# A change to a kernel

A Trainium2 kernel in raw Bass. Each change is traced through the code before it is run; then its result is given, and at the end why.

## The inputs

From the reference program:

~~~python
D_MODEL = 1024
BATCH = 1
SEQ = 512
DEPTH = 2
N_EVEN = (DEPTH + 1) // 2
N_ODD = DEPTH // 2
NORM_EPS = 1e-6
F32 = jnp.float32
GLA_HEADS = 4
GLA_DK = D_MODEL // 16
GLA_DV = D_MODEL // 8
GLA_RANK = 16
GLA_TAU = 16.0
GLA_CHUNK = 64
GLA_SIZES = (GLA_HEADS * GLA_DK, GLA_HEADS * GLA_DK, GLA_HEADS * GLA_DV, GLA_HEADS * GLA_DV, GLA_RANK)
GLA_COLS = 2 * GLA_HEADS * GLA_DK + 2 * GLA_HEADS * GLA_DV + GLA_RANK
RWKV_HEADS = 8
RWKV_N = 64
RWKV_WIDTH = RWKV_HEADS * RWKV_N
RWKV_LORA_W = 64
RWKV_LORA_A = 64
RWKV_LORA_G = 128
RWKV_CHUNK = 16
RWKV_DECAY_SCALE = 0.6065306597126334
RWKV_GN_EPS = RWKV_N * 1e-5
RWKV_L2_EPS = 1e-12
RWKV_SIZES = (RWKV_WIDTH, RWKV_LORA_W, RWKV_WIDTH, RWKV_WIDTH, RWKV_LORA_A, RWKV_LORA_G)
RWKV_COLS = 3 * RWKV_WIDTH + RWKV_LORA_W + RWKV_LORA_A + RWKV_LORA_G
AB_COLS = GLA_COLS + RWKV_COLS
LRU_WIDTH = D_MODEL // 2
LRU_BLOCKS = 4
LRU_BLOCK = LRU_WIDTH // LRU_BLOCKS
LRU_C = 8.0
LRU_CONV = 4
MLSTM_HEADS = 4
MLSTM_CONV = 4
def setup_inputs(seed=0):
    out = dict(first_inputs(seed))
    for name, value in second_inputs(seed + 1).items():
        if name != "x":
            out[name + "_2"] = value
    return out
def setup_inputs(seed=0):
    import zlib
    import numpy as np
    out = dict(_drawn_inputs(seed))
    spreads = {}
    factors = {'mem_norm_g': 7.102,
     'gla_norm_g': 3.429,
     'rwkv_k_k': 8.0,
     'rwkv_k_a': 3.467,
     'rwkv_ln_g': 4.212,
     'rwkv_ln_b': 2.939,
     'lru_gate_b': 8.0,
     'mlstm_conv_b': 3.911,
     'mlstm_norm_g': 5.795,
     'norm_xattn_g': 8.0,
     'mla_q_a_norm_2': 4.958,
     'mla_kv_a_norm_2': 2.924,
     'mla_q_norm_2': 5.066,
     'mla_k_norm_2': 5.043}
    for name, (base, spread) in spreads.items():
        noise = np.random.default_rng([zlib.crc32(name.encode()), seed]).standard_normal(out[name].shape)
        drawn = base * np.exp(spread * noise) if base else spread * noise
        out[name] = jnp.asarray(drawn.astype(out[name].dtype))
    for name, factor in factors.items():
        out[name] = (out[name] * factor).astype(out[name].dtype)
    return out
~~~

## The kernel

This version passes the check below. Parts that the changes do not touch are left out, as marked.

~~~python
from contextlib import ExitStack
import itertools
import numpy as np
import concourse.bass as bass
from concourse import mybir
F32 = mybir.dt.float32
F32R = mybir.dt.float32r
ALU = mybir.AluOpType
ACT = mybir.ActivationFunctionType
AXX = mybir.AxisListType.X
P = 128
T = 512
# ... lines 13 to 15 left out
NRAW = 3
# ... lines 17 to 56 left out
CON, NCON = spans(CONSTS)
# ... lines 58 to 95 left out
NEVER = (None, 0)
class Sig:
    def __init__(self, sem):
        self.sem, self.n, self.total, self.at, self.counted = sem, 0, 0, {}, False
    def up(self, *event, by=1):
        self.n += by
        self.total = max(self.total, self.n)
        self.at[event] = self.n
        return self.sem, by
    def mark(self, *event):
        self.at[event] = self.n
    def of(self, *event):
        if self.counted:
            return self.sem, self.at[event]
        return self.sem, 1
    def begin(self):
        self.n, self.counted = 0, True
    def own(self):
        return self.sem, self.n
    def end(self):
        return self.sem, self.total
class Stage:
    def __init__(self, name, sem):
        self.name = name
        self.P, self.V, self.A, self.G = (Sig(sem(f"{name}_done_{q}")) for q in ("tensor", "vector", "scalar", "gpsimd"))
# ... lines 121 to 128 left out
class Eng:
    def __init__(self, e):
        self.e, self.passed, self.lnexp = e, {}, False
    def wait_ge(self, *events):
        for sem, v in events:
            if v and self.passed.get(sem.name, 0) < v:
                self.e.wait_ge(sem, v)
                self.passed[sem.name] = v
    def mm(self, out, lhsT, rhs, start=True, stop=True):
        return self.e.matmul(out, lhsT, rhs, start=start, stop=stop, skip_group_check=True)
    def tr(self, out, in_, ident):
        return self.e.transpose(out, in_, ident)
    def tables(self, f):
# ... lines 142 to 144 left out
        elif f not in (ACT.Ln, ACT.Exp, ACT.Square, ACT.Copy):
            self.lnexp = False
    def act(self, out, in_, f, bias=0.0, scale=1.0, acc=None):
        return self.e.activation(out, in_, f, bias=bias, scale=scale, accum_out=acc)
    def copy(self, out, in_, scale=1.0):
        return self.e.activation(out, in_, ACT.Copy, scale=scale)
    def cp(self, out, in_):
        return self.e.tensor_copy(out, in_)
    def tt(self, out, a, b, op):
        return self.e.tensor_tensor(out, a, b, op)
    def ts(self, out, a, s1, s2=None, op0=ALU.mult, op1=None):
        if op1 is None:
            return self.e.tensor_scalar(out, a, s1, None, op0)
        return self.e.tensor_scalar(out, a, s1, s2, op0, op1)
    def stt(self, out, a, s, b, op0, op1):
        return self.e.scalar_tensor_tensor(out=out, in0=a, scalar=s, in1=b, op0=op0, op1=op1)
# ... lines 161 to 170 left out
    def dma(self, out, in_):
        return self.e.dma_start(out, in_)
class Src:
    def __init__(self, hi, lo):
        self.hi, self.lo = hi, lo
class Banks:
    def __init__(self, aps):
        self.aps, self.where, self.before, self.freed, self.stage = aps, {}, {}, {}, ""
        self.begin()
# ... lines 180 to 182 left out
        self.turn, self.latest = {}, [None] * len(self.aps)
    def take(self, *key, of=range(8)):
        n = self.turn.get(of, 0)
        self.turn[of] = n + 1
        b = of[n % len(of)]
        full = self.name(key)
        self.where[full], self.before[full], self.latest[b] = b, self.latest[b], full
        return self.aps[b]
    def empty(self, *key):
        return self.freed.get(self.before[self.name(key)], NEVER)
    def ap(self, *key):
        return self.aps[self.where.get(self.name(key), 0)]
class Unit:
    def __init__(self, hi, lo, kts, cols):
        self.kts = kts
        self.hi, self.lo = (t[:, 0:kts * cols].rearrange("p (k n) -> p k n", k=kts) for t in (hi, lo))
class Weights:
    def __init__(self, raw, hi, lo, landed, made_hi, made_lo):
        self.raw, self.hi, self.lo = raw, hi, lo
        self.landed, self.made_hi, self.made_lo = landed, made_hi, made_lo
        self.units, self.number, self.used, self.stage = [], {}, {}, ""
# ... lines 204 to 207 left out
    def take(self, name, parts, cols):
        n = self.n
        self.n += 1
        kts = -(-parts[0][0].shape[0] // P)
# ... lines 212 to 214 left out
        return Unit(self.hi[n % NSPL], self.lo[n % NSPL], kts, cols)
    def ready(self, name):
        return self.made_lo.of(self.number[self.stage, name])
    def pieces(self, n):
        parts, cols, kts = self.units[n]
        raw = self.raw[n % NRAW][:, 0:kts * cols].rearrange("p (k n) -> p k n", k=kts)
# ... lines 221 to 227 stand in the diff
    def halves(self, n):
        parts, cols, kts = self.units[n]
        raw, hi, lo = (t[:, 0:kts * cols].rearrange("p (k n) -> p k n", k=kts)
                       for t in (self.raw[n % NRAW], self.hi[n % NSPL], self.lo[n % NSPL]))
        rows = parts[0][0].shape[0]
        full = rows // P
        if full:
            yield raw[:, 0:full, :], hi[:, 0:full, :], lo[:, 0:full, :]
        if rows % P:
            s = slice(0, rows % P)
            yield raw[s, full:full + 1, :], hi[s, full:full + 1, :], lo[s, full:full + 1, :]
    def load(self, sp):
# ... lines 240 to 248 stand in the diff
            act.wait_ge(self.landed[n % NRAW].of(n), self.used.get(n - NSPL, NEVER))
            *first, final = self.halves(n)
            for raw, hi, _ in first:
                act.copy(hi, raw)
            if n in self.folded:
                parts, maker, tile = self.folded[n]
                act.wait_ge(maker.of("sums", tile))
                act.copy(final[1], final[0]).then_inc(*self.made_hi.up("quarters", n))
                for sums, hi, _ in parts[:-1]:
                    act.copy(hi, sums)
                act.copy(parts[-1][1], parts[-1][0]).then_inc(*self.made_hi.up(n))
            else:
                act.copy(final[1], final[0]).then_inc(*self.made_hi.up(n))
            self.n_hi += 1
    def rest(self, dve, name, ahead=NSPL):
        while self.n_lo < min(len(self.units), self.number.get((self.stage, name), 0) + ahead):
            n = self.n_lo
            dve.wait_ge(self.made_hi.of("quarters", n) if n in self.folded else self.made_hi.of(n))
# ... lines 267 to 281 left out
    for _ in range(n):
# ... lines 283 to 289 left out
def build(nc, D, phases):
    ctx = ExitStack()
    with ctx:
# ... lines 293 to 296 left out
        def sem(name):
            return ctx.enter_context(nc.semaphore(name))
        ps = Banks([ctx.enter_context(nc.psum_tensor(f"ps{i}", [P, 512], F32))[:, :] for i in range(8)])
        kvd = nc.dram_tensor("kv_scratch", (2, P, 4096), F32, kind="Internal").ap()
        kept = nc.dram_tensor("mem_scratch", (P, 4096), F32R, kind="Internal").ap()
# ... lines 302 to 304 left out
        xf = nc.alloc_sbuf_tensor_at("xf", [P, 8 * T], F32, offset=x0)[:, :]
        xl = nc.alloc_sbuf_tensor_at("xl", [P, 8 * T], F32, offset=x0 + 32 * T)[:, :]
# ... lines 307 to 313 stand in the diff
        par = sb("par", NVEC)
        sml = sb("sml", 72)
# ... lines 316 to 320 left out
        def h(k):
            return hT[:, k * T:(k + 1) * T]
        X8 = [Src(xhi[:, k * T:(k + 1) * T], xlo[:, k * T:(k + 1) * T]) for k in range(8)]
# ... lines 324 to 359 left out
        def con(name, stage, c0=0, n=None):
# ... lines 361 to 363 left out
        def mm3(pe, out, u, k, c0, c1, src, start, stop, rows=P):
# ... lines 365 to 368 left out
        def fm_units(name, n, parts, wide=256):
            out = []
            for b0 in range(0, n, wide):
                bn = min(wide, n - b0)
                ps_ = [(a[:, max(0, b0 - o):min(a.shape[1], b0 + bn - o)], max(0, o - b0))
                       for a, o in parts if o < b0 + bn and o + a.shape[1] > b0]
# ... lines 375 to 393 stand in the diff
                                if early and i == raw - 1:
                                    S.P.mark("norm", "read", k)
                        if early and i == raw - 1 and k < u.kts - 1:
                            i_.then_inc(*up(S.P, "norm", "read", k))
                        if fine and k < u.kts - 1:
# ... lines 399 to 404 left out
        def tm_tensor(pe, S, units, src, made, of=range(8), by_tiles=False):
# ... lines 406 to 432 left out
        def add_tensor(pe, S, units, src, rows, made, of=range(8), by_tiles=False):
# ... lines 434 to 454 left out
        def add_vector(dve, S, units, carry=None):
# ... lines 456 to 466 left out
        def add_scalar(act, S, units, carry=None):
# ... lines 468 to 474 left out
        def rstd_scalar(act, S, bank, rows, N, F, eps, out, event):
            act.tables(ACT.Ln)
            act.act(out, bank[0:rows, 0:N], ACT.Ln, bias=eps_of(eps)[0:rows, :], scale=1.0 / F).then_inc(*up(S.A))
            act.wait_ge(S.A.own())
            return act.act(out, out, ACT.Exp, scale=-0.5)
        class Norm:
            def __init__(self, S, name, src, dst, gcol, F, N=T, before=tuple, ready=None, dfree=None):
                self.S, self.name, self.src, self.dst, self.gcol, self.F, self.N = S, name, src, dst, gcol, F, N
                self.sq, self.rs = [al(N), al(N)], al(N)
                self.before, self.ready, self.dfree = before, ready, dfree
            def made(self, k):
                return self.S.V.of(self.name, "lo" if isinstance(self.dst[k], Src) else "out", k)
            def tensor(self, pe, of=range(8)):
                S, N, nm = self.S, self.N, self.name
# ... lines 489 to 496 left out
            def scalar(self, act):
                S, N, nm = self.S, self.N, self.name
# ... lines 499 to 529 left out
            def low(self, dve, k):
                S, nm, d = self.S, self.name, self.dst[k]
                dve.wait_ge(S.A.of(nm, "hi", k), S.V.of(nm, "product", k))
                dve.tt(d.lo, self.sq[k % 2], d.hi.bitcast(F32), ALU.subtract).then_inc(*up(S.V, nm, "lo", k))
        class Carry:
            def __init__(self, S, name, i):
                self.S, self.name, self.i = S, name, i
                self.acc, *self.sq = (arena[:, NORM_AT + n * T:NORM_AT + (n + 1) * T] for n in range(3))
            def begin(self, dve):
                pass
            def gain(self, k):
                return par_col(self.name, self.i, k)
            def made(self, k):
                return self.S.V.of("raw_lo", k)
# ... lines 544 to 550 left out
            def vector(self, dve, k):
                S = self.S
                dve.wait_ge(S.A.of("raw_hi", k), S.V.own())
                dve.stt(X8[k].lo, h(k), self.gain(k), X8[k].hi.bitcast(F32), ALU.mult, ALU.subtract).then_inc(
                    *up(S.V, "raw_lo", k))
# ... lines 556 to 561 left out
        class Fresh:
            def __init__(self, S, carry):
                self.S, self.carry = S, carry
                self.rs = arena[:, NORM_AT + 3 * T:NORM_AT + 4 * T]
                self.mid = (4, 5)
            def raw(self, k):
                return self.carry.made(k)
            def made(self, k):
                return self.S.V.of("norm", "lo", k)
            def root(self):
                return self.S.A.of("norm", "root")
            def sum(self, pe, of=range(8)):
                S, C = self.S, self.carry
# ... lines 575 to 578 left out
            def scalar(self, act, midway):
                S, C = self.S, self.carry
# ... lines 581 to 583 left out
                for k in range(8):
                    if k == self.mid[0]:
                        midway()
                    act.wait_ge(S.V.of("norm", "product", k), S.P.of("norm", "read", k))
                    act.copy(X8[k].hi, C.sq[k % 2]).then_inc(*up(S.A, "norm", "hi", k))
            def vector(self, dve, midway):
                S, C = self.S, self.carry
                dve.wait_ge(self.root())
                for k in range(8):
# ... lines 593 to 595 left out
                    dve.stt(C.sq[k % 2], h(k), C.gain(k), self.rs, ALU.mult, ALU.mult).then_inc(
                        *up(S.V, "norm", "product", k))
                    if k:
                        self.low(dve, k - 1)
                self.low(dve, 7)
            def low(self, dve, k):
                S = self.S
# ... lines 603 to 608 stand in the diff
        def setup():
            S = Stage("setup", sem)
# ... lines 611 to 616 stand in the diff
                for i in range(4):
                    sp.dma(xt[:, i, :], D["x"][i * P:(i + 1) * P, :]).then_inc(*l_x[i].up("x", by=16))
            def gpsimd(pool):
                pool.zero(ident)
                pool.zero(ones, 1.0)
                for v in EPS:
                    pool.zero(eps_of(v), v)
                pool.e.memset(sml[:, 59:60], 0.0).then_inc(*up(S.G, "cleared"))
                pool.wait_ge(S.G.own())
                pool.e.affine_select(out=ident, in_=ident, compare_op=ALU.not_equal, fill=1.0, base=0,
                                     pattern=[[-1, P]], channel_multiplier=1).then_inc(*up(S.G, "ident"))
# ... lines 628 to 634 stand in the diff
                for i in range(4):
                    pe.wait_ge(l_x[i].of("x"))
                    for k in range(8):
                        i_ = pe.tr(bs[k][:, i * P:(i + 1) * P], xt[:, i, k * P:(k + 1) * P], ident)
# ... lines 639 to 658 stand in the diff
        class Memory:
            def __init__(self, S, l, src, st, made, of):
                self.S, self.src, self.st, self.made, self.of = S, src, st, made, of
                self.sent = [landing(f"kv{l}_sent0"), landing(f"kv{l}_sent1")]
                wkv = D["xattn_wkv"][l]
                self.keys = fm_units(f"key{l}", 1024, [(wkv[:, 0:1024], 0)])
# ... lines 665 to 672 left out
            def vector(self, dve):
                for unit, _, _ in self.out:
                    W.rest(dve, unit)
                    yield
# ... lines 677 to 684 left out
            def gpsimd(self, pool):
                for n, (_, _, dst) in enumerate(self.out):
                    pool.wait_ge(self.S.A.of("kv", n))
                    pool.dma(dst, self.st[n % 2][:, 0:256]).then_inc(*self.sent[n % 2].up("sent", n, by=16))
                    yield
            def ends(self):
                return [s.end() for s in self.sent]
        def xattn(l, before, prev, nxt, memory):
# ... lines 693 to 699 left out
            units = fm_units("q", 1024, [(D["xattn_wq"][l], 0)])
# ... lines 701 to 704 left out
            def tensor(pe):
# ... lines 706 to 718 left out
                def squares():
# ... lines 720 to 885 left out
            def gpsimd(pool):
                pool.wait_ge(*ends(), *memory.ends())
                pool.dma(kv, kvd[l]).then_inc(*l_kv.up("x", by=16))
                carry.gpsimd(pool)
            return S, tensor, vector, scalar, gpsimd, None
        class FreshKept(Fresh):
            def __init__(self, S, carry, kept):
                super().__init__(S, carry)
                self.kept = kept
# ... lines 895 to 915 left out
            def low(self, dve, k):
                S = self.S
                dve.wait_ge(S.A.of("norm", "hi", k), S.V.of("norm", "product", k))
                dve.tt(X8[k].lo, self.kept[:, k, :], X8[k].hi.bitcast(F32), ALU.subtract).then_inc(
                    *up(S.V, "norm", "lo", k))
# ... lines 921 to 1082 left out
                def made(name, x, y, op):
                    dve.wait_ge(S.V.own())
                    dve.tt(tq[name][0], x, y, op).then_inc(*up(S.V, name, "sum"))
                def low(name):
                    x, hi, lo = tq[name]
                    dve.wait_ge(S.A.of(name))
                    dve.tt(lo, x, hi.bitcast(F32), ALU.subtract).then_inc(*up(S.V, name))
# ... lines 1090 to 1169 left out
                def high(name):
                    x, hi, lo = tq[name]
                    act.wait_ge(S.V.of(name, "sum"))
                    act.copy(hi, x).then_inc(*up(S.A, name))
# ... lines 1174 to 1242 left out
            def gpsimd(pool):
                pool.wait_ge(*ends())
                carry.gpsimd(pool)
            return S, tensor, vector, scalar, gpsimd, None
        def folded(stage, w_u, w_g, w_down, ends, prev, nxt):
# ... lines 1248 to 1364 left out
            def vector(dve):
# ... lines 1366 to 1371 left out
                def low(name):
                    x, hi, lo = tq[name]
                    dve.wait_ge(S.A.of(name))
                    dve.tt(lo, x, hi.bitcast(F32), ALU.subtract).then_inc(*up(S.V, name))
                def up_tile(n):
                    W.rest(dve, ("up", n))
                    y, g = tb[n % 2], gb[n % 2]
                    if n >= FIRST:
                        finish(n - 1)
                        for name, dst, half in (("b", y, slice(0, H)), ("c", y, slice(H, T)), ("d", g, slice(0, H)),
                                                ("a", g, slice(H, T))):
                            made = {"b": "p2", "c": "c12", "d": "p4", "a": "u3"}[name]
# ... lines 1384 to 1436 left out
            def scalar(act):
# ... lines 1438 to 1441 left out
                def high(name):
                    x, hi, lo = tq[name]
                    act.wait_ge(S.V.of(name, "sum"))
                    act.copy(hi, x).then_inc(*up(S.A, name))
# ... lines 1446 to 1488 left out
            def gpsimd(pool):
                pool.wait_ge(*ends())
                pool.wait_ge(S.V.of("t4"))
                for n in range(FIRST, nt):
# ... lines 1493 to 1496 left out
                    pool.wait_ge(W.landed[m % NRAW].of(m), W.made_lo.of(m - 2))
# ... lines 1498 to 1503 left out
                if carry:
                    carry.gpsimd(pool)
# ... lines 1506 to 1512 stand in the diff
            seg, seg_src, l_seg = con("seg", "gla")
            mi, mi_src, l_mi = con("m64i", "gla")
            qk, vT, g, alr = al(2048), al(2048), al(2048), al(T)
            mt = arena[:, at[0]:at[0] + 2048].rearrange("p (i c) -> p i c", i=2)
            la, t1, ep, *ke = (al(T) for _ in range(5))
# ... lines 1518 to 1523 left out
            u_qk = fm_units("qk", 512, [(Wi[:, 0:512], 0)])
            u_v = [(("v", "unit", n), [(Wi[n * 512:n * 512 + 512, 512:1024], 0)], 512) for n in range(2)]
            u_g = fm_units("g", 512, [(Wi[:, 1024:1536], 0)])
# ... lines 1527 to 1531 left out
            memory = Memory(S, 0, mem, sent, lambda k: S.V.of("mem_lo", k), range(6, 8))
            S.l_kept = landing("mem_kept")
            of = (0, 1, 2, 3, 4, 5)
            def heads():
                return ((("s", 0),), (("s", 1),), (("o", 0),), (("s", 2), ("o", 1)), (("sum", 0),), (("s", 3), ("o", 2)),
                        (("sum", 1),), (("o", 3),), (("sum", 2),), (("sum", 3),))
            def tensor(pe):
                def run(stream):
                    for _ in stream:
# ... lines 1541 to 1547 stand in the diff
                    pe.wait_ge(S.V.of("ke", p), ps.empty("ke", p))
                    for i in range(4):
                        i_ = pe.tr(b[:, i * P:(i + 1) * P], ke[p][:, i * P:(i + 1) * P], ident)
# ... lines 1551 to 1562 left out
                def part(what, hd):
# ... lines 1564 to 1577 left out
                            i_ = pe.mm(b[:, c * 64:(c + 1) * 64], SS[p][r0:r0 + 64, c * P:(c + 1) * P],
                                       q[r0:r0 + 64, c * 64:(c + 1) * 64], False, c == 7)
                    else:
# ... lines 1581 to 1590 stand in the diff
                    i_.then_inc(*up(S.P, "turn", k))
                bs = [ps.take("v", i, of=(0, 1, 2, 3)) for i in range(4)]
                for n, (name, parts, bn) in enumerate(u_v):
                    u = W.take(name, parts, bn)
                    for i in range(4):
                        c = slice(i * P, (i + 1) * P)
                        pe.wait_ge(W.ready(name), ps.empty("v", i))
                        for k in range(4):
                            x = X8[4 * n + k]
                            pe.wait_ge(norm.made(4 * n + k))
# ... lines 1601 to 1608 left out
                    if not n:
                        i_.then_inc(*up(S.P, "v", "first", unit=name))
                gates = fm_tensor(pe, S, u_g, X8, norm.made, of=(4, 5, 6, 7))
                for p in range(2):
                    next(gates)
                    turn(p)
                    next(gates)
                    updates(p)
                blocks = memory.tensor(pe)
                for parts in heads():
                    next(blocks)
# ... lines 1620 to 1639 stand in the diff
                            ALU.mult, ALU.subtract).then_inc(*up(S.V, "mem_lo", k, frees=("turn", k)))
                W.rest(dve, u_v[0][0])
                dve.wait_ge(l_seg.of("x"), l_mi.of("x"))
                def decay(p):
                    q, k, e = qk[:, p * T:(p + 1) * T], qk[:, (2 + p) * T:(3 + p) * T], ke[p]
                    dve.wait_ge(S.P.of("la", p), S.A.of("em", 0) if p else NEVER, S.V.own())
                    dve.ts(la, ps.ap("la", p), par_col("gla_b_alpha", 0, p), None, ALU.add).then_inc(
                        *up(S.V, frees=("la", p)))
                    dve.wait_ge(S.V.own())
                    dve.stt(t1, la, -1.0, la, ALU.mult, ALU.max).then_inc(*up(S.V, "abs", p))
                    dve.ts(e, la, 0.0, None, ALU.min).then_inc(*up(S.V))
                    dve.wait_ge(S.A.of("qk", 2 + p))
                    dve.tt(k, k, norm.rs, ALU.mult).then_inc(*up(S.V))
                    dve.wait_ge(S.A.of("log1p", p), S.V.own())
                    dve.tt(la, e, t1, ALU.subtract).then_inc(*up(S.V))
                    dve.wait_ge(S.V.own())
                    dve.scan(la, seg, la, 0.0, ALU.mult, ALU.add).then_inc(*up(S.V, "decay", p))
                    dve.wait_ge(S.A.of("ep", p))
                    dve.stt(q, q, 0.125, ep, ALU.mult, ALU.mult).then_inc(*up(S.V))
                    dve.wait_ge(S.A.of("em", p))
                    dve.tt(k, k, t1, ALU.mult).then_inc(*up(S.V))
                    dve.cp(EL[p], chunks(ep)[:, :, 63]).then_inc(*up(S.V))
                    dve.wait_ge(S.V.own())
                    dve.tt(chunks(e), chunks(k), over(EL[p], 64), ALU.mult).then_inc(*up(S.V, "ke", p))
                def states(p):
                    s = SS[p]
                    dve.wait_ge(S.A.of("U", p, 1))
                    dve.cp(s[:, P:2 * P], U[:, 0:P]).then_inc(*up(S.V))
# ... lines 1668 to 1671 left out
                def part(what, hd):
# ... lines 1673 to 1676 left out
                    elif what == "sum":
                        o = oss[hd % 2]
# ... lines 1679 to 1700 stand in the diff
                    pass
                for _ in add_vector(dve, S, out):
                    pass
# ... lines 1704 to 1723 stand in the diff
                        *up(S.A, "mem_hi", k))
                W.round(act, u_v[0][0])
                def decay(p):
                    act.wait_ge(S.V.of("abs", p))
                    act.tables(ACT.Exp)
                    act.act(t1, t1, ACT.Exp, scale=-1.0).then_inc(*up(S.A))
                    act.wait_ge(S.A.own())
                    act.act(t1, t1, ACT.Ln, bias=1.0).then_inc(*up(S.A, "log1p", p))
                    act.wait_ge(S.V.of("decay", p), S.V.of("ke", 0) if p else NEVER)
                    act.act(ep, la, ACT.Exp, scale=1.0 / 16).then_inc(*up(S.A, "ep", p))
                    act.wait_ge(S.A.own())
                    act.act(t1, la, ACT.Exp, scale=-1.0 / 16).then_inc(*up(S.A, "em", p))
                decay(0)
                W.round(act, u_v[1][0])
# ... lines 1738 to 1758 stand in the diff
                        act.act(sqs[hd % 2], ps.ap("o", hd), ACT.Square).then_inc(*up(S.A, "square", hd))
                    elif what == "sum":
# ... lines 1761 to 1773 stand in the diff
                    pass
            def early(pool):
                pool.dma(mt, D["mem"].rearrange("(i p) c -> p i c", p=P)).then_inc(*l_mem.up("x", by=16))
            set_up.early = early
            def gpsimd(pool):
                pool.wait_ge(*ends())
                pool.dma(wal, wal_src).then_inc(*l_wal.up("x", by=16))
                pool.dma(seg, seg_src).then_inc(*l_seg.up("x", by=16))
                pool.dma(mi, mi_src).then_inc(*l_mi.up("x", by=16))
                pool.wait_ge(S.A.of("mem_hi", 7), S.V.of("mem_lo", 7))
                pool.dma(kept, split[:, 0:4096]).then_inc(*S.l_kept.up("x", by=16))
# ... lines 1785 to 1788 left out
        def rwkv(ends, nxt, l_kept):
            S = Stage("rwkv", sem)
# ... lines 1791 to 1821 left out
            ready = lambda k: NEVER
# ... lines 1823 to 1836 left out
            def streams(q, features, heads, tail, project, first, blocks, last):
# ... lines 1838 to 1845 left out
                def dense():
                    units = itertools.chain(project(q, 0), project(q, 1), project(q, 2), project(q, 3), first(q), blocks(q))
# ... lines 1848 to 2345 left out
            S = Stage("mix1", sem)
# ... lines 2347 to 2786 left out
            def gain(self, k):
                return self.gains[:, k:k + 1]
            def first_gain(self, k):
                return par_col(*self.first, k)
            def scalar(self, act, k, done):
                act.wait_ge(self.S.V.of("gains"))
                super().scalar(act, k, done)
                act.act(self.sq_b[k % 2], h(k), ACT.Square, scale=self.first_gain(k)).then_inc(*up(self.S.A, "square_b", k))
# ... lines 2795 to 2802 left out
            def root(self):
                return self.S.V.of("norm", "roots")
# ... lines 2805 to 2832 left out
        def even(ends, prev, nxt):
            S = Stage("even", sem)
# ... lines 2835 to 2890 left out
            def tensor(pe):
                def run(stream):
                    for _ in stream:
                        pass
# ... lines 2895 to 2907 left out
                values = tm_tensor(pe, S, u_v, X8, norm.raw, of=(4, 5, 6, 7, 0, 1, 2, 3), by_tiles=True)
# ... lines 2909 to 3110 left out
                def low(g):
                    dve.wait_ge(S.A.of("mix", g), S.V.of("product", g))
                    dve.tt(mixA[g].lo, om[g % 2], mixA[g].hi.bitcast(F32), ALU.subtract).then_inc(*up(S.V, "mix", g))
# ... lines 3114 to 3233 left out
                def root(name, F, r):
                    act.wait_ge(S.P.of("nsum", name), S.V.of("stream", 7))
                    rstd_scalar(act, S, ps.ap(name), P, T, F, 1e-6, r, None).then_inc(*up(S.A, name, frees=(name,)))
# ... lines 3237 to 3351 left out
        def odd(ends, prev, nxt):
            S = Stage("retention", sem)
# ... lines 3354 to 3383 left out
                def run(stream):
                    for _ in stream:
                        pass
# ... lines 3387 to 3443 left out
            def vector(dve):
# ... lines 3445 to 3466 left out
                def gate(hd, d):
# ... lines 3468 to 3527 left out
            def scalar(act):
# ... lines 3529 to 3535 left out
                def root(hd):
                    act.wait_ge(S.P.of("sum", hd))
                    rstd_scalar(act, S, ps.ap("sum", hd), P, T, 512, 1e-6, rs, None).then_inc(
                        *up(S.A, "root", hd, frees=("sum", hd)))
# ... lines 3540 to 3592 left out
            def gpsimd(pool):
# ... lines 3594 to 3596 left out
                c0 = CON["dec"][0]
# ... lines 3598 to 3606 left out
        def output(ends):
            S = Stage("output", sem)
# ... lines 3609 to 3636 left out
        first = setup()
# ... lines 3638 to 3654 left out
        then(lambda S: folded("swiglu0", D["ffn_w_gate_2"][0], D["ffn_w_up_2"][0], D["ffn_w_down_2"][0],
                              S.ends, S.carry, lambda S: Carry(S, "norm_mix_2", 1)))
        then(lambda S: odd(S.ends, S.carry, ("norm_ffn_2", 1)))
        then(lambda S: folded("swiglu1", D["ffn_w_gate_2"][1], D["ffn_w_up_2"][1], D["ffn_w_down_2"][1],
                              S.ends, S.carry, None))
# ... lines 3660 to 3666 stand in the diff
                ps.turn[range(8)] = TURN[S.name]
                tensor(pe)
# ... lines 3669 to 3718 left out
def lay_vecs(inp):
    mu = inp["rwkv_mu"][0]
    own = {
        "mu_r": mu[0:512], "mu_k": mu[576:1088], "mu_v": mu[1088:1600],
        "mu_wa": np.concatenate([mu[512:576], mu[1600:1664]]), "mu_g": mu[1664:1792],
        "mla_q_norm_x": rotated(inp["mla_q_norm_2"][0]), "mla_k_norm_x": rotated(inp["mla_k_norm_2"][0]),
        "b_i": inp["mlstm_b_if"][0, 0:4], "b_f": inp["mlstm_b_if"][0, 4:8],
    }
    cols = []
# ... lines 3728 to 3734 left out
    return np.ascontiguousarray(np.concatenate(cols, axis=1))
# ... lines 3736 to 3738 left out
    def put(name, a, c0=0, r0=0):
# ... lines 3740 to 3754 left out
def kernel(**inputs):
# ... lines 3756 to 3764 left out
    for name, a in data.items():
        a = np.ascontiguousarray(a)
        arrays[f"in_{name}"] = a
        D[name] = nc.dram_tensor(f"in_{name}", a.shape, mybir.dt.from_np(a.dtype), kind="ExternalInput").ap()
# ... lines 3769 to 3773 left out
~~~

## The check

Each version is built for the chip and then run in the instruction-level simulator with its race detector on. The run must end, and the outputs must be finite and agree with the reference within bounds. A version can fail by a data race, a semaphore race, a deadlock, NaN or inf, wrong values, a read of memory that it has not written, or a refusal by the build. The simulator fills memory that was never written with NaN and refuses most reads of bytes that still belong to an earlier tile.

## Change 1, to the kernel above

~~~diff
--- before.py
+++ after.py
@@ -221,7 +221,10 @@
         for src, c0 in parts:
             rows, m = src.shape
             full = rows // P
-            if full:
+            if n == 0:
+                for k in (0, 4):
+                    yield raw[:, k:k + 4, c0:c0 + m], src[k * P:(k + 4) * P, :].rearrange("(k p) n -> p k n", p=P)
+            elif full:
                 yield raw[:, 0:full, c0:c0 + m], src[0:full * P, :].rearrange("(k p) n -> p k n", p=P)
             if rows % P:
                 yield raw[0:rows % P, full:full + 1, c0:c0 + m], src[full * P:rows, :].unsqueeze(1)
@@ -240,9 +243,28 @@
         for n in range(len(self.units)):
             if n >= NRAW:
                 sp.wait_ge(self.made_lo.of(n - NRAW))
-            for raw, src in self.pieces(n):
-                sp.dma(raw, src).then_inc(*self.landed[n % NRAW].up(n, by=16))
+            for i, (raw, src) in enumerate(self.pieces(n)):
+                if n == 0 and i == 0:
+                    sp.dma(raw, src).then_inc(*self.landed[NRAW].up("first", by=16))
+                    yield
+                else:
+                    sp.dma(raw, src).then_inc(*self.landed[n % NRAW].up(n, by=16))
             yield
+    def first(self, i):
+        parts, cols, kts = self.units[0] if self.units else ((), 256, 8)
+        raw, hi, lo = (t[:, 0:kts * cols].rearrange("p (k n) -> p k n", k=kts)[:, 4 * i:4 * i + 4, :]
+                       for t in (self.raw[0], self.hi[0], self.lo[0]))
+        return raw, hi, lo, (0,) if i else ("first",)
+    def round_first(self, act, i):
+        raw, hi, _, event = self.first(i)
+        act.wait_ge(self.landed[0].of(0) if i else self.landed[NRAW].of("first"))
+        act.copy(hi, raw).then_inc(*self.made_hi.up(*event))
+        self.n_hi = i
+    def rest_first(self, dve, i):
+        raw, hi, lo, event = self.first(i)
+        dve.wait_ge(self.made_hi.of(*event))
+        dve.tt(lo, raw, hi.bitcast(F32), ALU.subtract).then_inc(*self.made_lo.up(*event))
+        self.n_lo = i
     def round(self, act, name, ahead=NSPL):
         while self.n_hi < min(len(self.units), self.number.get((self.stage, name), 0) + ahead):
             n = self.n_hi
@@ -307,7 +329,7 @@
         raw_w = [sb(f"wraw{i}", WSLOT) for i in range(NRAW)]
         whi = [sbr(f"whi{i}", WSLOT) for i in range(NSPL)]
         wlo = [sbr(f"wlo{i}", WSLOT) for i in range(NSPL)]
-        W = Weights(raw_w, whi, wlo, [Sig(sem(f"weights_landed{i}")) for i in range(NRAW)],
+        W = Weights(raw_w, whi, wlo, [Sig(sem(f"weights_landed{i}")) for i in (*range(NRAW), "_first")],
                     Sig(sem("weights_hi")), Sig(sem("weights_lo")))
         ident = sb("ident", P)
         ones = sb("ones", P)
@@ -375,19 +397,21 @@
                 out.append(((name, "unit", b0), ps_, bn,
                             [((name, (b0 + m0) // P), m0, min(P, bn - m0)) for m0 in range(0, bn, P)]))
             return out
-        def fm_tensor(pe, S, units, src, made, N=T, of=range(8), fresh=None, fine=False, sum_at=2, raw=1, other={}):
+        def fm_tensor(pe, S, units, src, made, N=T, of=range(8), fresh=None, fine=False, sum_at=2, raw=1, other={}, halves=False):
             for i, (name, parts, bn, blocks) in enumerate(units):
                 u = W.take(name, parts, bn)
                 early = fresh if i < raw else None
                 for group in [blocks] if fresh and i < 2 else [[b] for b in blocks]:
                     bs = [ps.take(*key, of=other.get(key, of)) for key, _, _ in group]
                     for k in range(u.kts):
-                        if early and i == 0 and k == sum_at:
+                        if early and 8 * i + k == sum_at:
                             early.sum(pe, of)
                         for (key, m0, m), b in zip(group, bs):
                             pe.wait_ge(early.raw(k) if early else made(k))
                             if k == 0:
-                                pe.wait_ge(W.ready(name), ps.empty(*key))
+                                pe.wait_ge(W.made_lo.of("first") if halves and i == 0 else W.ready(name), ps.empty(*key))
+                            if k == 4 and halves and i == 0:
+                                pe.wait_ge(W.ready(name))
                             i_ = mm3(pe, b[0:m, 0:N], u, k, m0, m0 + m, src[k], k == 0, k == u.kts - 1)
                             if k == u.kts - 1:
                                 i_.then_inc(*up(S.P, *key, unit=name if key == blocks[-1][0] else None))
@@ -603,6 +627,42 @@
                 dve.wait_ge(S.A.of("norm", "hi", k), S.V.of("norm", "product", k))
                 dve.tt(X8[k].lo, self.carry.sq[k % 2], X8[k].hi.bitcast(F32), ALU.subtract).then_inc(
                     *up(S.V, "norm", "lo", k))
+        class FreshRows(Fresh):
+            def __init__(self, S, carry, squares):
+                super().__init__(S, carry)
+                self.squares = squares
+            def sum(self, pe, of=range(8)):
+                S, C = self.S, self.carry
+                b = ps.take("norm", "sum", of=of)
+                pe.wait_ge(S.V.of("norm", "diagonal"), ps.empty("norm", "sum"))
+                for i in range(4):
+                    c = slice(i * P, (i + 1) * P)
+                    i_ = pe.mm(b[:, c], ones, C.acc[:, c])
+                i_.then_inc(*up(S.P, "norm", "sum"))
+            def column(self, act):
+                S, C = self.S, self.carry
+                act.wait_ge(C.S.A.of("squares", 3))
+                rstd_scalar(act, S, self.squares, P, 4, 1024, 1e-6, self.squares, None).then_inc(*up(S.A, "norm", "column"))
+            def diagonal(self, dve):
+                S, C = self.S, self.carry
+                dve.wait_ge(S.A.of("norm", "column"))
+                for i in range(4):
+                    dve.ts(C.acc[:, i * P:(i + 1) * P], ident, self.squares[:, i:i + 1], None, ALU.mult).then_inc(
+                        *up(S.V, "norm", "diagonal"))
+            def made(self, k):
+                return self.raw(k)
+            def scalar(self, act):
+                S = self.S
+                act.wait_ge(S.P.of("norm", "sum"))
+                act.copy(self.rs, ps.ap("norm", "sum")).then_inc(*up(S.A, "norm", "root", frees=("norm", "sum")))
+            def product(self, dve, k):
+                S, C = self.S, self.carry
+                dve.wait_ge(S.A.of("norm", "hi", k - 2) if k > 1 else self.root(), S.V.own())
+                dve.stt(C.sq[k % 2], h(k), C.gain(k), self.rs, ALU.mult, ALU.mult).then_inc(*up(S.V, "norm", "product", k))
+            def high(self, act, k, last):
+                S, C = self.S, self.carry
+                act.wait_ge(S.V.of("norm", "product", k), last)
+                act.copy(X8[k].hi, C.sq[k % 2]).then_inc(*up(S.A, "norm", "hi", k))
         def layer_norm(S, name, i, before, ready):
             return Norm(S, "x", [h(k) for k in range(8)], X8, lambda k: par_col(name, i, k), 1024,
                         before=before, ready=ready)
@@ -611,6 +671,7 @@
             at[0] = 4096
             S.carry = carry = Carry(S, "norm_mix_g", 0)
             xt = al(4096).rearrange("p (i c) -> p i c", i=4)
+            junk, S.squares = al(1024), sml[:, 52:56]
             l_x, l_par = [landing(f"x{i}") for i in range(4)], landing("par")
             S.l_par, S.l_x = l_par, l_x
             def sync(sp):
@@ -628,7 +689,6 @@
                 pool.dma(par, D["vecs"]).then_inc(*l_par.up("x", by=16))
                 pool.wait_ge(*(l.of("x") for l in l_x))
                 S.early(pool)
-                carry.gpsimd(pool)
             def tensor(pe):
                 pe.wait_ge(S.G.of("ident"))
                 bs = [ps.take("turn", k) for k in range(8)]
@@ -639,20 +699,38 @@
                         if i == 3:
                             i_.then_inc(*up(S.P, "turn", k))
             def vector(dve):
-                W.rest(dve, None, 1)
+                W.rest_first(dve, 0)
                 dve.wait_ge(l_par.of("x"), S.G.of("ident"))
+                dve.wait_ge(S.P.of("turn", 0))
+                dve.cp(h(0), ps.ap("turn", 0)).then_inc(*up(S.V, "h", 0))
                 for k in range(8):
-                    dve.wait_ge(S.P.of("turn", k))
+                    dve.wait_ge(S.A.of("h", 1) if k == 1 else S.A.of("raw_hi", k))
+                    dve.stt(X8[k].lo, ps.ap("turn", k), carry.gain(k), X8[k].hi.bitcast(F32), ALU.mult, ALU.subtract).then_inc(
+                        *up(S.V, "raw_lo", k, frees=("turn", k) if k < 2 else None))
+                    if k == 2:
+                        W.rest_first(dve, 1)
+                for k in (2, 4, 6):
                     dve.cp(h(k), ps.ap("turn", k)).then_inc(*up(S.V, "h", k, frees=("turn", k)))
-                    if k:
-                        carry.vector(dve, k - 1)
-                carry.vector(dve, 7)
             def scalar(act):
+                act.tables(ACT.Ln)
                 act.wait_ge(S.G.of("ident"))
-                W.round(act, None, 1)
+                W.round_first(act, 0)
+                for i in range(3):
+                    act.wait_ge(l_x[i].of("x"), S.A.own())
+                    act.act(junk, xt[:, i, :], ACT.Square, acc=S.squares[:, i:i + 1]).then_inc(*up(S.A, "squares", i))
                 act.wait_ge(l_par.of("x"))
                 for k in range(8):
-                    carry.scalar(act, k, S.V.of("h", k))
+                    act.wait_ge(S.P.of("turn", k))
+                    act.copy(X8[k].hi, ps.ap("turn", k), scale=carry.gain(k)).then_inc(*up(S.A, "raw_hi", k))
+                    if k == 1:
+                        act.copy(h(1), ps.ap("turn", 1)).then_inc(*up(S.A, "h", 1))
+                    elif k == 2:
+                        W.round_first(act, 1)
+                act.wait_ge(S.A.own())
+                act.act(junk, xt[:, 3, :], ACT.Square, acc=S.squares[:, 3:4]).then_inc(*up(S.A, "squares", 3))
+                for k in (3, 5, 7):
+                    act.wait_ge(S.V.of("raw_lo", k))
+                    act.copy(h(k), ps.ap("turn", k)).then_inc(*up(S.A, "h", k, frees=("turn", k)))
             return S, tensor, vector, scalar, gpsimd, sync
         MEM_AT = 4096
         mem = [Src(split[:, k * 512:k * 512 + 256], split[:, k * 512 + 256:k * 512 + 512]) for k in range(8)]
@@ -1506,7 +1584,7 @@
             return S, tensor, vector, scalar, gpsimd, None
         def gla(ends, set_up):
             S = Stage("gla", sem)
-            norm = Fresh(S, set_up.carry)
+            norm = FreshRows(S, set_up.carry, set_up.squares)
             at[0] = MEM_AT
             mixA = [als() for _ in range(4)]
             wal, wal_src, l_wal = mat("walpha")
@@ -1541,7 +1619,7 @@
                         pass
                 def decay(p):
                     b = ps.take("la", p, of=(4, 5))
-                    pe.wait_ge(l_wal.of("x"), S.A.of("alr", 0), ps.empty("la", p))
+                    pe.wait_ge(l_wal.of("x"), S.V.of("alr", 0), ps.empty("la", p))
                     pe.mm(b, wal[0:16, p * P:(p + 1) * P], alr[0:16, :]).then_inc(*up(S.P, "la", p))
                 def turn(p):
                     b = ps.take("ke", p, of=(0, 1))
@@ -1581,10 +1659,10 @@
                         pe.wait_ge(S.A.of("square", hd), ps.empty("sum", hd))
                         i_ = pe.mm(b, ones, sqs[hd % 2])
                     i_.then_inc(*up(S.P, what, hd))
-                run(fm_tensor(pe, S, u_qk, X8, norm.made, fresh=norm, sum_at=6, raw=2))
+                run(fm_tensor(pe, S, u_qk, X8, norm.made, fresh=norm, sum_at=12, raw=2, halves=True))
                 run(fm_tensor(pe, S, u_a, X8, norm.made))
                 for k in range(8):
-                    b = ps.take("turn", k)
+                    b = ps.take("turn", k, of=tuple(range(8)))
                     pe.wait_ge(S.V.of("mem", 1), ps.empty("turn", k))
                     for i in range(2):
                         i_ = pe.tr(b[:, i * P:(i + 1) * P], mt[:, i, k * P:(k + 1) * P], ident)
@@ -1620,20 +1698,23 @@
                     for what, hd in parts:
                         part(what, hd)
                 run(blocks)
-                run(add_tensor(pe, S, out, mixA, [P] * 4, lambda k: S.V.of("mix_lo", k)))
+                run(add_tensor(pe, S, out, mixA, [P] * 4, lambda k: S.V.of("mix_lo", k), of=(0, 1, 2, 3, 4, 5, 7, 6)))
             def vector(dve):
                 W.rest(dve, u_qk[0][0])
                 dve.wait_ge(*ends())
+                W.rest(dve, u_qk[1][0])
+                norm.diagonal(dve)
                 for i in range(2):
                     dve.wait_ge(S.A.of("mem_root"))
                     dve.ts(mt[:, i, :], mt[:, i, :], mem_rs[:, i:i + 1], None, ALU.mult).then_inc(*up(S.V, "mem", i))
-                norm.vector(dve, lambda: W.rest(dve, u_qk[1][0]))
                 for key, _, _ in u_qk[0][3]:
                     dve.wait_ge(S.P.of(*key), norm.root())
                     dve.tt(qk[:, key[1] * T:(key[1] + 1) * T], ps.ap(*key), norm.rs, ALU.mult).then_inc(
                         *up(S.V, *key, frees=key))
-                W.rest(dve, u_qk[1][0])
                 W.rest(dve, u_a[0][0])
+                dve.wait_ge(S.P.of("alr", 0))
+                dve.tt(alr[0:16, :], ps.ap("alr", 0)[0:16, :], norm.rs[0:16, :], ALU.mult).then_inc(
+                    *up(S.V, "alr", 0, frees=("alr", 0)))
                 for k in range(8):
                     dve.wait_ge(S.A.of("mem_hi", k))
                     dve.stt(mem[k].lo, ps.ap("turn", k)[:, 0:256], par_col("mem_norm_g", None, k), mem[k].hi.bitcast(F32),
@@ -1679,22 +1760,35 @@
                         dve.wait_ge(S.A.of("root", hd), S.A.of("mix_hi", hd - 2) if hd > 1 else NEVER, S.V.own())
                         dve.stt(o, ps.ap("o", hd), par_col("gla_norm_g", 0, hd), rss[hd % 2], ALU.mult, ALU.mult).then_inc(
                             *up(S.V, frees=("o", hd)))
-                        dve.wait_ge(S.V.own())
+                        dve.wait_ge(S.A.of("g", hd), S.V.own())
                         dve.tt(o, o, g[:, hd * T:(hd + 1) * T], ALU.mult).then_inc(*up(S.V, "mix", hd))
                         dve.wait_ge(S.A.of("mix_hi", hd), S.V.own())
                         dve.tt(mixA[hd].lo, o, mixA[hd].hi.bitcast(F32), ALU.subtract).then_inc(*up(S.V, "mix_lo", hd))
+                def gate(n):
+                    dve.wait_ge(S.P.of("g", n))
+                    dve.tt(g[:, n * T:(n + 1) * T], ps.ap("g", n), norm.rs, ALU.mult).then_inc(
+                        *up(S.V, "gate", n, frees=("g", n)))
                 decay(0)
                 W.rest(dve, u_v[1][0])
                 decay(1)
                 W.rest(dve, u_g[0][0])
+                gate(0)
+                W.rest(dve, u_g[1][0])
+                gate(1)
                 states(0)
-                W.rest(dve, u_g[1][0])
+                gate(2)
+                gate(3)
                 blocks = memory.vector(dve)
                 next(blocks)
                 states(1)
                 for n, parts in enumerate(heads()):
                     if n:
                         next(blocks)
+                    if n < 8:
+                        norm.product(dve, n)
+                    if 0 < n < 9:
+                        norm.low(dve, n - 1)
+                    W.rest(dve, memory.out[n + 1][0])
                     for what, hd in parts:
                         part(what, hd)
                 for _ in blocks:
@@ -1704,20 +1798,20 @@
             def scalar(act):
                 W.round(act, u_qk[0][0])
                 act.wait_ge(*ends())
+                norm.column(act)
                 act.wait_ge(l_mem.of("x"))
                 for i in range(2):
                     act.act(SS[i], mt[:, i, :], ACT.Square, acc=mem_rs[:, i:i + 1]).then_inc(*up(S.A))
                 act.wait_ge(S.A.own())
                 rstd_scalar(act, S, mem_rs, P, 2, 1024, 1e-6, mem_rs, None).then_inc(*up(S.A, "mem_root"))
-                norm.scalar(act, lambda: W.round(act, u_qk[1][0]))
+                W.round(act, u_qk[1][0])
+                norm.scalar(act)
                 for name, _, _, blocks in u_qk[1:]:
                     W.round(act, name)
                     for key, _, _ in blocks:
                         act.wait_ge(S.P.of(*key))
                         act.copy(qk[:, key[1] * T:(key[1] + 1) * T], ps.ap(*key)).then_inc(*up(S.A, *key, frees=key))
                 W.round(act, u_a[0][0])
-                act.wait_ge(S.P.of("alr", 0))
-                act.copy(alr[0:16, :], ps.ap("alr", 0)[0:16, :]).then_inc(*up(S.A, "alr", 0, frees=("alr", 0)))
                 for k in range(8):
                     act.wait_ge(S.P.of("turn", k))
                     act.copy(mem[k].hi, ps.ap("turn", k)[:, 0:256], scale=par_col("mem_norm_g", None, k)).then_inc(
@@ -1738,21 +1832,19 @@
                 decay(1)
                 for i in range(4):
                     act.wait_ge(S.P.of("v", i))
-                    act.copy(vT[:, i * T:(i + 1) * T], ps.ap("v", i)).then_inc(*up(S.A, "v", i, frees=("v", i)))
-                def gate(n):
-                    act.wait_ge(S.P.of("g", n))
-                    act.tables(ACT.Silu)
-                    act.act(g[:, n * T:(n + 1) * T], ps.ap("g", n), ACT.Silu).then_inc(*up(S.A, "g", n, frees=("g", n)))
+                    act.copy(vT[:, i * T:(i + 1) * T], ps.ap("v", i), scale=norm.squares[:, i:i + 1]).then_inc(*up(S.A, "v", i, frees=("v", i)))
                 for p in range(2):
                     W.round(act, u_g[p][0])
-                    gate(2 * p)
                     act.wait_ge(S.P.of("ke", p), S.P.of("U", 0, 1) if p else NEVER)
                     act.copy(keT, ps.ap("ke", p)).then_inc(*up(S.A, "keT", p, frees=("ke", p)))
-                    gate(2 * p + 1)
                     for par_ in range(2):
                         act.wait_ge(S.P.of("U", p, par_), S.V.of("states", 0) if p else S.A.of("mem_root"))
                         act.copy(U.rearrange("p (n e d) -> p n e d", e=2, d=P)[:, :, par_, :],
                                  chunks(ps.ap("U", p, par_), 4)).then_inc(*up(S.A, "U", p, par_, frees=("U", p, par_)))
+                def gate(n):
+                    act.wait_ge(S.V.of("gate", n))
+                    act.tables(ACT.Silu)
+                    act.act(g[:, n * T:(n + 1) * T], g[:, n * T:(n + 1) * T], ACT.Silu).then_inc(*up(S.A, "g", n))
                 def part(what, hd):
                     if what == "o":
                         act.wait_ge(S.P.of("o", hd), S.P.of("sum", hd - 2) if hd > 1 else NEVER, S.A.own())
@@ -1761,13 +1853,22 @@
                         act.wait_ge(S.P.of("sum", hd), S.V.of("mix", hd - 2) if hd > 1 else NEVER)
                         rstd_scalar(act, S, ps.ap("sum", hd), P, T, P, 1e-6, rss[hd % 2], None).then_inc(
                             *up(S.A, "root", hd, frees=("sum", hd)))
+                        if hd == 3:
+                            next(blocks)
                         act.wait_ge(S.V.of("mix", hd))
                         act.copy(mixA[hd].hi, oss[hd % 2]).then_inc(*up(S.A, "mix_hi", hd))
                 blocks = memory.scalar(act)
-                for parts in heads():
+                for n, parts in enumerate(heads()):
+                    if n == 0:
+                        W.round(act, memory.keys[0][0])
+                        for hd in range(4):
+                            gate(hd)
                     next(blocks)
+                    W.round(act, memory.out[n + 1][0])
                     for what, hd in parts:
                         part(what, hd)
+                    if n < 8:
+                        norm.high(act, n, S.P.of("g", 3))
                 for _ in blocks:
                     pass
                 for _ in add_scalar(act, S, out):
@@ -3660,7 +3761,7 @@
         then(lambda S: output(S.ends))
         def at_stage(S):
             ps.stage = W.stage = S.name
-        TURN = {"setup": 0, "gla": 2, "rwkv": 0, "xattn0": 5, "ffn0": 0, "mix1": 7, "xattn1": 0, "ffn1": 0, "even": 0, "swiglu0": 0, "retention": 2, "swiglu1": 0, "output": 0}
+        TURN = {"setup": 0, "gla": 0, "rwkv": 0, "xattn0": 5, "ffn0": 0, "mix1": 7, "xattn1": 0, "ffn1": 0, "even": 0, "swiglu0": 0, "retention": 2, "swiglu1": 0, "output": 0}
         def tensor_program(pe):
             for S, tensor, _, _, _, _ in stages:
                 at_stage(S)
~~~

### Trace

1. The diff in order.
- `pieces` splits unit 0 into k-tiles 0-3 and 4-7.
- `load` puts the first piece on a new signal `landed[NRAW]`, with one more `yield`.
- `first`, `round_first` and `rest_first` are new and handle half units.
- `fm_tensor` gains `halves` and the test `8 * i + k == sum_at`.
- `FreshRows` is new: row statistics in `sml[:, 52:56]`, a diagonal in `C.acc`, and the normalized X8 made late.
- Setup: `junk`, squares on scalar, PSUM reads shared between vector and scalar, `carry.gpsimd` removed.
- gla: `alr` and the gates move to vector, v is scaled by `squares`, `product`/`high`/`low` sit inside `heads()`, bank orders change, and TURN for gla becomes 0.

2. Does the half split keep its counts? Unit 0 is `Wi[:, 0:256]`, one part of 1024 rows, so two pieces. `landed[NRAW].up("first")` reaches 16 on its own semaphore and `landed[0]` reaches 16 with piece 2, so neither wait can be met by the other DMA. `made_hi` and `made_lo` get `("first",)` = 1 and `(0,)` = 2. `n_hi = i` ends at 1, so `round` goes on with unit 1. Tensor waits `made_lo.of("first")` at k=0 and `W.ready(name)` at k=4. Tiles and waits match.

3. Setup banks. Bank k holds turn k. Scalar order: raw_hi 0, raw_hi 1, h 1, raw_hi 2, round_first(1), raw_hi 3..7, squares 3, h 3, 5, 7. Vector order: h 0, raw_lo 0, raw_lo 1 (after A "h" 1), raw_lo 2..7, h 2, 4, 6. Is a bank freed while a reader remains? Bank 0 is freed at raw_lo 0, which follows raw_hi 0 and h 0. Bank 1 is freed after h 1. Bank 3 is freed at scalar h 3, which waits raw_lo 3. Bank 6 is freed at h 6, last on vector. Each free covers both readers.

4. Do two engines touch one bank at once? `dve.cp(h(0), ps.ap("turn", 0))` waits only for P turn 0, and so does `act.copy(X8[0].hi, ps.ap("turn", 0), ...)`. Nothing orders them. Both are reads, so no byte can change. The Trainium skill's PSUM page says that reads by two engines of one bank and quadrant collide on the chip. Whether the check counts two reads as a conflict is not printed. All other pairs are ordered: raw_lo k follows raw_hi k, and h 3 follows raw_lo 3. This stays as a risk.

5. Squares. Scalar waits `l_x[i]` for i=0..2. For i=3 it comes after P turn 7, which tensor issues after its `l_x[3]` wait. `junk` rewrites are separated by `S.A.own()`. `column` waits squares 3 and writes rstd in place. Whether `sml[:, 52:56]` is free elsewhere sits on omitted lines; the printed `59:60` does not meet it. `junk` is at 8192..9216 of the arena, where gla's later buffers begin, but the pool DMA of `wal` follows `ends()`.

6. Values. `diagonal` gives ident × rstd of tokens i*128+p. `ones` times it puts rstd of token c in every row of column c, the value `rs` must hold. Four matmuls with start set, on disjoint columns, accumulate nothing later, so cleared bits are harmless. v has token rows, so `scale=norm.squares[:, i:i+1]` is the matching per-partition factor. q and alr are multiplied by `rs` on vector, k inside `decay`, g in `gate`. Every consumer of raw X8 gets rstd exactly once. The later scalar read of `squares` is ordered through column, diagonal, and tensor's sum and v.

7. Start of gla for deadlock. Vector `W.rest(u_qk[1])` before `diagonal` needs hi of unit NSPL, which scalar makes after `column` and the memory root, once tensor has used unit 0. Tensor's unit 0 needs only raw_lo and its own halves. The sum is issued at i=1, k=4, so unit 0 finishes without it. Scalar then waits P sum in `norm.scalar`, and vector's diagonal has no further need of scalar. No cycle.

8. Banks in gla with TURN 0: q 0, 1; k 2, 3; sum 4; alr 5. `turn` with `of=tuple(range(8))` starts its own counter, banks 0..7. Turn 4 waits the free of sum by scalar root; turn 5 waits V "alr". Vector makes alr after `norm.root()` and before its mem_lo waits, so that clears. `la` 0 in bank 4 follows turn 4, freed by mem_lo 4.

9. Gates: g0..g3 in banks 4..7. Vector: gate(0), rest(u_g[1]), gate(1), states(0), gate(2), gate(3). That rest needs scalar's `round(u_g[1])`, which follows the U(0) copies and needs P g1. Tensor issues g0, turn 0, g1, updates(0); none printed waits for gate(1). g2 is in bank 6, not behind g0. The bank of U is on omitted lines. Scalar's in-place Silu waits V gate, and vector's later `dve.wait_ge(S.A.of("g", hd), S.V.own())` covers the result.

10. The heads loop. n=0: vector product 0, rest(out[1]), which is unit keys 0, made already. Scalar: gates, block 0, high 0 after product 0 and P g3. n=1: product 1, low 0 after hi 0; rest(out[2]) needs scalar round, which needs tensor's block 1, issued before any part of trip 1. n=5: product 5 waits hi 3, done two trips before. n=8: low 7 only. n=9: scalar does block 9, root 3, then `next(blocks)` for block 10; tensor issues sum 3 and then block 10, whose unit was rounded by `round(out[8])`, with vector's rest(out[8]) ahead of its part. No cycle.

11. Overwrites. `high` writes X8 hi after P g3, the last raw reader; low follows hi. `C.sq[k % 2]` is rewritten at product k after hi k-2 and, through `S.V.own()`, low k-2. Low 7 on vector precedes mix_lo 3, so what follows the out projection sees it. h is read by product before the additions, which need mix_lo. `C.sq` now lives through heads; arena placement of other buffers is on omitted lines.

12. Removed code: `carry.gpsimd` and `carry.scalar` fed the old running sum, which `FreshRows.sum` no longer reads. C.acc's first reader follows the diagonal write.

13. Weighing. The riskiest new access is the pair of unordered reads of bank 0 in setup. It leaves every byte as it was and the free covers both, but a checker strict on banks would report it first. All write-read orders that are printed close, and no wait cycle was found. The forecast is a pass, with a bank conflict as the main alternative.

Verdict before the run: it passes the check (chance of passing: 64 in 100).

### Result

The version failed with a data race.

~~~text
PsumBankConflict: PSUM bank conflict (core 0): Activation READ(ps0) and the earlier DVE READ(ps0) both use PSUM bank 0, partitions 0-31, and nothing orders them: the earlier instruction is DVE instruction #2 and engine Activation is only synchronized with DVE instructions through #0.
Prior Instruction I-18366 : DVE TensorCopy wait:S[setup_done_tensor]>=1 out=[dt.float32@hT_set:[[4096, 128], [1, 512]]] in=[dt.float32@ps0_set:[[512, 128], [1, 512]]]  update:S[setup_done_vector]++1
Current Instruction I-23761 : ACT Activation wait:S[setup_done_tensor]>=1 out=[dt.float32r@xhi_set:[[4096, 128], [1, 512]]] in=[dt.float32@ps0_set:[[512, 128], [1, 512]], 0, dt.float32@par_set+8:[[405, 128], [1, 1]], 0] func=ActivationFunctionType.Copy  update:S[setup_done_scalar]++1
~~~

## Trying a fix

Step 4 of the trace already found this fault. The prior DVE `TensorCopy` is `dve.cp(h(0), ps.ap("turn", 0))`, the current ACT `Activation` is raw_hi 0, and both wait only for `setup_done_tensor` at 1 before they read bank 0. A repair must order these two reads; the other printed setup pairs are ordered.

~~~diff
--- before.py
+++ after.py
@@ -702,5 +702,5 @@
                 W.rest_first(dve, 0)
                 dve.wait_ge(l_par.of("x"), S.G.of("ident"))
-                dve.wait_ge(S.P.of("turn", 0))
+                dve.wait_ge(S.P.of("turn", 0), S.A.of("raw_hi", 0))
                 dve.cp(h(0), ps.ap("turn", 0)).then_inc(*up(S.V, "h", 0))
                 for k in range(8):
~~~

The vector copy of bank 0 now starts after scalar's raw_hi 0 has completed, and scalar reads that bank no more. Scalar reaches raw_hi 0 through DMA, gpsimd and tensor events only, so no wait cycle arises. The wait was needed one instruction later anyway, and no count changes. The main risk is a fault hidden so far: arena placement on left-out lines, banks in gla, or the late product, high and low writes inside `heads()`. Chance of passing: 71 in 100.

The patched version passed the check.

The run confirms that the added wait closes the bank 0 race and that it hid no second fault that the check finds; the patched version was not run on a chip. The patch cures the fault. Besides ordering the two reads, it holds vector's copy behind what scalar does before raw_hi 0, its first three squares included. The forecast's "DMA, gpsimd and tensor events only" leaves out scalar's own `S.A.own()` waits, which cannot close a cycle with vector.

## Why change 1 failed

The rule that decides the case is that two engines may not access one PSUM bank and quadrant with nothing ordering them, reads against reads included. The message applies it, and the Trainium skill's PSUM page states it too.

Before the change, scalar's part in setup was `carry.scalar(act, k, S.V.of("h", k))`, which is handed the event of vector's copy, and the low halves were made from `h(k)` in SBUF. In the printed lines of setup only vector read the turn banks; the body of `carry.scalar` is left out.

A chip could be harmed: the page reports `PSUM_COLLISION`, status 1004, and mostly wrong data for colliding readers when such reads overlap. Whether these two would overlap on a chip was not measured.

The trace in hindsight. Step 4 found the exact pair and then misjudged it. It wrote "Both are reads, so no byte can change", which the PSUM page it cited contradicts: colliding readers mostly get wrong data. Its remark that the check's view of two reads "is not printed" is true of the check's description, but the page makes read against read an error on the chip, which was reason enough to treat the pair as a fault. Step 13 repeated the mistake with "It leaves every byte as it was" and ranked an unordered pair below a pass.

Step 3 listed the order of both engines and asked only whether a bank is freed too early, not whether the readers are ordered against each other. For k = 1 the code itself shows the care needed: `S.A.of("h", 1) if k == 1` holds vector behind both scalar reads. In the patched version the added wait gives bank 0 the same care.

Step 10's claim that unit keys 0 is "made already" at trip 0 rests on left-out lines; it played no part in the failure.

To carry over. When a change lets two engines access one PSUM bank in the same quadrant, check that waits, direct or through other engines, order every pair of their accesses there, reads against reads included; a shared wait on the producer orders neither reader against the other.
